# Conditioned two-layer block with feed-forward, bidirectional state-space and gated-MLP phases

A Trainium2 kernel in Tile, and a series of changes to it. Each change is traced through the code, then its result is given.

The kernel carries 512 latent tokens in four 128-row blocks and 256 context tokens in two, through feed-forward phases, a state-space phase `ssd` of eight groups and a gated MLP. `split` cuts each large matmul operand into a rounded high part and its residual, and three matmuls per product accumulate in PSUM. TensorE multiplies and transposes, ScalarE evaluates activations and copies high parts, VectorE and GpSimd do the elementwise work, and the sync queue loads weights. Tiles come from tagged pools with fixed slot counts, among them four `ps` and four `pb` banks, three `ja` and two `ub` slots and a rotating ring of `w` and `w2` slots; the tile framework orders conflicting accesses of different engines with semaphores. The second half of a normalisation, which transposes rows into feature-major operands, can be kept as a closure in `posts` and popped later.

## The inputs

The reference program's inputs, by name, type and shape:

~~~text
x: float32 [1, 512, 1024]
c: float32 [1, 1024]
ctx: float32 [1, 256, 1024]
c_ctx: float32 [1024]
ada_w: float32 [2, 1024, 9216]
ada_b: float32 [2, 9216]
norm_g: float32 [2, 6, 1024]
ffn_w_in: float32 [2, 2, 1024, 5632]
ffn_w_out: float32 [2, 2, 2816, 1024]
ssd_w_in: float32 [1, 1024, 6208]
ssd_conv_w: float32 [1, 5, 4096]
ssd_conv_b: float32 [1, 4096]
ssd_dt_bias: float32 [1, 2, 32]
ssd_A_log: float32 [1, 2, 32]
ssd_D: float32 [1, 32]
ssd_norm_g: float32 [1, 2048]
ssd_w_out: float32 [1, 2048, 1024]
gm_w_in: float32 [1, 1024, 4096]
gm_v_g: float32 [1, 2048]
gm_v_b: float32 [1, 2048]
gm_w_s: float32 [1, 8, 128, 128]
gm_b_s: float32 [1, 8, 128]
gm_w_out: float32 [1, 2048, 1024]
~~~

## The kernel

This version passes the check below. Parts that the changes do not touch are left out, as marked.

~~~python
import math
from contextlib import ExitStack, contextmanager
from itertools import chain, cycle, repeat
import concourse.bass as bass
import concourse.tile as tile
from concourse import mybir
F32 = mybir.dt.float32
F32R = mybir.dt.float32r
AF = mybir.ActivationFunctionType
ALU = mybir.AluOpType
PSUM = bass.MemoryType.PSUM
DRAM = bass.MemoryType.DRAM
D = 1024
SEQ = 512
CTX = 256
KC = 8
NT = 4
NTC = 2
FF = 2816
NFP = FF // 128
EPS = 1e-6
NG = 8
def f32(ap):
    return ap.bitcast(F32)
def build(tc, I, out, upto=99):
    nc = tc.nc
    es = ExitStack()
    V, S, G, T, Q = nc.vector, nc.scalar, nc.gpsimd, nc.tensor, nc.sync
    def pool(name, bufs=1, space=None, stack=None, side="left"):
        kw = {"side": side} if space is None else {"space": space}
        if space is not DRAM:
            kw["reuse_waits"] = "tile"
        return (stack or es).enter_context(tc.tile_pool(name=name, bufs=bufs, **kw))
# ... lines 34 to 41 left out
    def nm(s):
        cnt[0] += 1
        return f"{s}_{cnt[0]}"
    def ps_tile(tag="ps", bufs=4):
        return psp.tile([128, 512], F32, tag=tag, name=nm("ps"), bufs=bufs)
    chp = pool("chp")
    def ja(shape=(128, 1024)):
        return chp.tile(list(shape), F32, tag="ja", name=nm("ja"), bufs=3)
    def ub(shape=(128, 1024)):
        return chp.tile(list(shape), F32, tag="ub", name=nm("ub"), bufs=2)
    def sm(n=1):
        return smp.tile([128, n], F32, tag=f"sm{n}", name=nm("sm"), bufs=12)
    NW = 8
    ring = [None]
    def extra_w(p, n, first=()):
        ring[0] = chain(first, cycle([(wp, "w", NW)] * NW + [(p, "w2", n)] * n))
    def w_tile(shape=(128, 1024)):
        p, tag, n = next(ring[0])
        return p.tile(list(shape), F32R, tag=tag, name=nm("w"), bufs=n)
    raws = [None]
    def extra_raw(p, n):
        raws[0] = cycle([(rawp, "raw", 3)] * 3 + [(p, "raw2", n)] * n)
    extra_raw(None, 0)
    def raw_tile(shape=(128, 1024)):
        p, tag, n = next(raws[0])
        return p.tile(list(shape), F32, tag=tag, name=nm("raw"), bufs=n)
    def split(src, h, l, eng=None):
        S.copy(out=h, in_=src)
        (eng or V).tensor_tensor(out=l, in0=src, in1=f32(h), op=ALU.subtract)
    def load_w(dram, shape=(128, 1024), eng=None):
        r = raw_tile(shape)
        Q.dma_start(out=r, in_=dram)
        h, l = w_tile(shape), w_tile(shape)
        split(r, h, l, eng)
        return h, l
    def mm(o, a, b, start, stop):
        T.matmul(o, a, b, start=start, stop=stop)
    sc = const.tile([128, D], F32, name="sc")
    Q.dma_start(out=sc, in_=I["c"].to_broadcast([128, D]))
    S.activation(sc, sc, AF.Silu)
    ident = const.tile([128, 128], F32, name="ident")
    S.dma_start(out=ident, in_=I["consts"][:, :128])
    cols = const.tile([128, 240], F32, name="cols")
# ... lines 85 to 87 left out
    neghalf = const.tile([128, 2], F32, name="neghalf")
# ... lines 89 to 91 left out
    def load_x(src, stack):
        xp = pool(nm("xp"), stack=stack, side="right")
        ts = [xp.tile([128, D], F32, tag=f"x{t}", name=nm("x")) for t in range(NT)]
        for t in range(NT):
            Q.dma_start(out=ts[t], in_=src[t])
        return ts
    mods = const.tile([128, 2, 72], F32, name="mods")
    modc = const.tile([128, 40], F32, name="modc")
    pre = const.tile([128, 2, 3, 2, 8], F32, name="pre")
    prec = const.tile([128, 2, 2, 8], F32, name="prec")
    gates = const.tile([128, 8], F32, name="gates")
    gcol = const.tile([128, 8], F32, name="gcol")
    uh = up.tile([128, KC, SEQ], F32R, name="uh")
    ul = up.tile([128, KC, SEQ], F32R, name="ul")
# ... lines 106 to 121 left out
    def fin_mod(l, m, md, dst):
        a = md[:, m * 8:m * 8 + 8]
        s = m // 3
        b = ada_b[:, l, m * 8:m * 8 + 8]
        if m % 3 == 0:
            V.tensor_tensor(out=dst[:, 1, :], in0=a, in1=b, op=ALU.add)
        elif m % 3 == 1:
            V.scalar_tensor_tensor(out=a, in0=a, scalar=1.0, in1=b, op0=ALU.add, op1=ALU.add)
            V.tensor_tensor(out=dst[:, 0, :], in0=a, in1=norm_g[:, l, 2 * s, :], op=ALU.mult)
        else:
            V.tensor_tensor(out=a, in0=a, in1=b, op=ALU.add)
    bgq = [(0, f) for f in range(16, 72)] + [(1, f) for f in range(72)]
    bgpos = [0]
    def bg(n):
        for _ in range(n):
            if bgpos[0] < len(bgq):
                ada_tile(*bgq[bgpos[0]])
                bgpos[0] += 1
    def bg_until(l, m):
        while bgpos[0] + 16 < l * 72 + m * 8 + 8:
            bg(1)
    def gg_row(l, s, md, weight):
        m = 3 * s + 2
        gsb = smp.tile([128, 8], F32, tag="gsb", name=nm("gsb"), bufs=2)
        V.scalar_tensor_tensor(out=gsb, in0=md[:, m * 8:m * 8 + 8], scalar=weight * 32.0,
                               in1=norm_g[:, l, 2 * s + 1, :], op0=ALU.mult, op1=ALU.mult)
        pt = ps_tile()
        T.transpose(out=pt[:8, :128], in_=gsb, identity=ident)
        g8 = smp.tile([8, 128], F32, tag="g8", name=nm("g8"), bufs=2)
        V.tensor_copy(g8, pt[:8, :128])
        d = drp.tile([1, D], F32, name=nm("ggd"))
        Q.dma_start(out=d.rearrange("o (a b) -> (o a) b", a=8), in_=g8)
        row = chp.tile([128, D], F32, tag="row", name=nm("row"), bufs=1)
        Q.dma_start(out=row, in_=d.to_broadcast([128, D]))
        return row
    def post_norm(ps2, x, row, y_extra=None):
        junk = ja()
        ss = sm(2)
        for h in range(2):
            S.activation(junk[:, h * 512:(h + 1) * 512], ps2[h], AF.Square, accum_out=ss[:, h:h + 1])
        v = sm(2)
        G.tensor_tensor(out=v[:, 0:1], in0=ss[:, 0:1], in1=epsd, op=ALU.add)
        G.tensor_tensor(out=v[:, 1:2], in0=v[:, 0:1], in1=ss[:, 1:2], op=ALU.add)
        r = sm()
        G.tensor_tensor(out=r, in0=v[:, 1:2], in1=nhalf, op=ALU.pow)
        for h in range(2):
            hs = slice(h * 512, (h + 1) * 512)
            V.scalar_tensor_tensor(out=junk[:, hs], in0=ps2[h], scalar=r, in1=row[:, hs],
                                   op0=ALU.mult, op1=ALU.mult)
        V.tensor_tensor(out=x, in0=x, in1=junk, op=ALU.add)
        return junk
    def pre_norm(x, ab, dh, dl, t, xr=None):
        xr = ja() if xr is None else xr
        ss, v, r = sm(), sm(), sm()
        S.activation(xr, x, AF.Square, accum_out=ss)
        G.tensor_tensor(out=v, in0=ss, in1=epsd, op=ALU.add)
        G.tensor_tensor(out=r, in0=v, in1=nhalf, op=ALU.pow)
        V.tensor_scalar(xr, x, r, 32.0, op0=ALU.mult, op1=ALU.mult)
        return lambda: to_features(xr, ab, dh, dl, t)
    def to_features(xr, ab, dh, dl, t):
        u = ub((128, KC, 128))
        for q in range(2):
# ... lines 184 to 187 left out
            for k in range(4):
                kk = q * 4 + k
                pk = pt[:, k * 128:(k + 1) * 128]
                if k % 2:
                    V.tensor_scalar(u[:, kk, :], pk, ab[:, 0, kk:kk + 1], ab[:, 1, kk:kk + 1],
                                    op0=ALU.mult, op1=ALU.add)
                else:
                    S.activation(u[:, kk, :], pk, AF.Identity, scale=ab[:, 0, kk:kk + 1], bias=ab[:, 1, kk:kk + 1])
        ts = slice(t * 128, (t + 1) * 128)
# ... lines 197 to 201 left out
    def behind(on):
        with ExitStack() as st:
            for i in lasts if on else ():
                st.enter_context(tc.issue_after(i))
            yield
    def fm_mm(ps, w, uhh, ull, lo, hi):
        wh, wl = w
        wh3, wl3 = (z.rearrange("p (k m) -> p k m", k=KC) for z in (wh, wl))
        for k in range(KC):
            mm(ps, wh3[:, k], uhh[:, k, lo:hi], k == 0, False)
            mm(ps, wh3[:, k], ull[:, k, lo:hi], False, False)
            mm(ps, wl3[:, k], uhh[:, k, lo:hi], False, k == KC - 1)
    posts = []
    def out_gen(src, nch, wdram, toks, post, tail=4, bgn=0, spilled=False, banks=None, inter=None, now=99, slots=None):
        nt = len(toks)
        ps = [[ps_tile(banks or ("pb" if h else "ps")) for h in range(2)] for _ in toks]
        t0, ntok = toks[0] * 128, nt * 128
        def prep_h(cp):
            hh, hl = w_tile((128, 2, ntok)), w_tile((128, 2, ntok))
            if spilled and cp not in spilled:
                hs = raw_tile((128, 2, ntok))
                Q.dma_start(out=hs, in_=src[cp][:, :, t0:t0 + ntok])
            else:
                hs = src[cp][:, :, t0:t0 + ntok]
            split(hs, hh, hl)
            return hh, hl
        def mms(c, w, hx, t):
            (wh, wl), (hh, hl) = w, hx
            i = c % 2
            ts = slice(t * 128, (t + 1) * 128)
            first, last = c == 0, c == nch - 1
            for h in range(2):
                hs = slice(h * 512, (h + 1) * 512)
                mm(ps[t][h], hh[:, i, ts], wh[:, hs], first, False)
                mm(ps[t][h], hh[:, i, ts], wl[:, hs], False, False)
                mm(ps[t][h], hl[:, i, ts], wh[:, hs], False, last)
        held, pend = [], []
        for cp in range(nch // 2):
            if slots and 2 * cp == nch - tail:
                ring[0] = chain(slots, ring[0])
            hx = prep_h(cp)
            for i in range(2):
                c = 2 * cp + i
                w = load_w(wdram[c])
                if c >= nch - tail:
                    held.append((c, w, hx))
                    continue
                for t in range(nt):
                    mms(c, w, hx, t)
                if inter and c % 3 == 2:
                    inter.pop(0)()
                yield
            if 2 * cp < nch - tail:
                bg(bgn)
        for t in range(nt):
            for a in held:
                mms(*a, t)
            pend.append(post(toks[t], ps[t]))
            if 0 < t <= now and pend[0]:
                pend.pop(0)()
        posts.extend(z for z in pend if z)
    def out_phase(*a, **k):
        for _ in out_gen(*a, **k):
            pass
    def ffn_in(wdram, uhh, ull, ntok, fpool, bgn, nhalf_pairs=2, inter=None, start=None):
        hts = []
        box = [None]
        half = ntok // 2
        def fin(f, pg, pu):
            nb = 1024 // ntok
            if f % nb == 0:
                box[0] = fpool.tile([128, nb, ntok], F32, tag="hT", name=nm("hT"), bufs=11)
            if f % 2 == 0:
                hts.append(box[0][:, f % nb:f % nb + 2, :])
            sil = fpool.tile([128, ntok], F32, tag="sil", name=nm("sil"), bufs=2)
            S.activation(sil, pg[:, :ntok], AF.Silu)
            V.tensor_tensor(out=hts[-1][:, f % 2, :], in0=pu[:, :ntok], in1=sil, op=ALU.mult)
        first = []
        if start:
            nhalf_pairs = len(start)
            for f, (pg, pu) in enumerate(start):
                fin(f, pg, pu)
        for f in range(0 if start else nhalf_pairs):
            first.append((load_w(wdram[2 * f]), load_w(wdram[2 * f + 1]), ps_tile(), ps_tile("pb")))
            for j in range(2):
                fm_mm(first[f][2 + j][:, :half], first[f][j], uhh, ull, 0, half)
                if posts and f + j:
                    posts.pop(0)()
        while posts and not inter:
            posts.pop(0)()
        for f in range(len(first)):
            for j in range(2):
                fm_mm(first[f][2 + j][:, half:ntok], first[f][j], uhh, ull, half, ntok)
            fin(f, *first[f][2:])
        for f in range(nhalf_pairs, NFP):
            with behind(first and f < nhalf_pairs + 2):
                pp = []
                for j in range(2):
                    w = load_w(wdram[2 * f + j])
                    p = ps_tile("pb" if j else "ps")
                    fm_mm(p[:, :ntok], w, uhh, ull, 0, ntok)
                    pp.append(p)
                fin(f, *pp)
                bg(bgn)
            if inter:
                inter.pop(0)()
        return hts
    ucstk = ExitStack()
    ucp = pool("ucp", stack=ucstk, side="right")
    uch = ucp.tile([128, KC, CTX], F32R, name="uch")
    ucl = ucp.tile([128, KC, CTX], F32R, name="ucl")
    xsp = [drp.tile([128, D], F32, name=f"xsp{t}") for t in range(NT)]
# ... lines 314 to 316 left out
    def dump():
        for t in range(NT):
            Q.dma_start(out=out[t * 128:(t + 1) * 128, :], in_=xt[t])
        done[0] = True
    def ssd(ph, posts):
# ... lines 322 to 324 left out
        cw = sp.tile([128, 32, 6], F32, name="cw")
        Q.dma_start(out=cw, in_=I["conv"].rearrange("p (a b) -> p a b", a=32))
        hcol = sp.tile([64, 2], F32, name="hcol")
        Q.dma_start(out=hcol, in_=I["hcol"])
        ngc = sp.tile([128, 16], F32, name="ngc")
        Q.dma_start(out=ngc, in_=I["ssd_ng"])
        drow = sp.tile([128, 32], F32, name="drow")
        Q.dma_start(out=drow, in_=I["ssd_D"].to_broadcast([128, 32]))
        mk = sp.tile([128, 5, 128], F32R, name="mk")
        mr_ = ja((128, 5, 128))
        Q.dma_start(out=mr_, in_=I["consts"].rearrange("p (a b) -> p a b", a=6)[:, 1:, :])
        S.copy(out=mk, in_=mr_)
        mle, mge, mgt, mlt, mone = (mk[:, i, :] for i in range(5))
        le, ge = f32(mle), f32(mge)
        eps256 = sp.tile([128, 1], F32, name="eps256")
        V.memset(eps256, EPS * 256)
        acol = sp.tile([64, 1], F32, name="acol")
        S.activation(acol, hcol[:, 1:2], AF.Exp)
        V.tensor_scalar(acol, acol, -1.0, None, op0=ALU.mult)
        def tl(shape, tag, bufs, dt=F32):
            return sp.tile(list(shape), dt, tag=tag, name=nm(tag), bufs=bufs)
        r = raw_tile((128, KC, 64))
        Q.dma_start(out=r, in_=I["ssd_wdt"].rearrange("p (k m) -> p k m", k=KC))
        wdh, wdl = w_tile((128, KC, 64)), w_tile((128, KC, 64))
        split(r, wdh, wdl)
        def steps_mm(hh, ll, n):
            ps = ps_tile()
            for k in range(KC):
                mm(ps[:64, :n], wdh[:, k], hh[:, k, :], k == 0, False)
                mm(ps[:64, :n], wdh[:, k], ll[:, k, :], False, False)
                mm(ps[:64, :n], wdl[:, k], hh[:, k, :], False, k == KC - 1)
            return ps
        def steps(ps, n, full):
            ncn = n // 128
            z0, z1, w0, w1 = (tl((128, SEQ), t, b)[:64, :n] for t, b in (("ex", 5), ("ex", 5), ("wm", 2), ("wm", 2)))
            V.tensor_scalar(z0, ps[:64, :n], hcol[:, 0:1], None, op0=ALU.add)
            V.scalar_tensor_tensor(out=z1, in0=z0, scalar=-1.0, in1=z0, op0=ALU.mult, op1=ALU.min)
            S.activation(z1, z1, AF.Exp)
            V.tensor_scalar(w0, z1, 2.0, None, op0=ALU.add)
            V.reciprocal(out=w0, in_=w0)
            V.tensor_tensor(out=z1, in0=z1, in1=w0, op=ALU.mult)
            V.tensor_tensor(out=w0, in0=z1, in1=z1, op=ALU.mult)
            V.tensor_scalar(w1, w0, 1.0 / 17, None, op0=ALU.mult)
            for d in (15, 13, 11, 9, 7, 5, 3):
                V.scalar_tensor_tensor(out=w1, in0=w1, scalar=1.0 / d, in1=w0, op0=ALU.add, op1=ALU.mult)
            V.scalar_tensor_tensor(out=w1, in0=w1, scalar=1.0, in1=z1, op0=ALU.add, op1=ALU.mult)
            V.tensor_scalar(z0, z0, 0.0, None, op0=ALU.max)
            V.scalar_tensor_tensor(out=z0, in0=w1, scalar=2.0, in1=z0, op0=ALU.mult, op1=ALU.add)
            V.tensor_scalar(z1, z0, acol, None, op0=ALU.mult)
            pt = ps_tile("pb")
            for c in range(ncn):
                T.transpose(out=pt[:, c * 64:c * 64 + 64], in_=z0[:, c * 128:(c + 1) * 128], identity=ident[:64, :64])
                T.transpose(out=pt[:, 256 + c * 64:320 + c * 64], in_=z1[:, c * 128:(c + 1) * 128],
                            identity=ident[:64, :64])
            f = "x" if full else "c"
            dt = tl((128, 2, ncn, 32), "dt" + f, 1)
            da = ub((128, 2, ncn, 32))
            S.copy(out=dt.rearrange("p a c h -> p c a h"),
                   in_=pt[:, :ncn * 64].rearrange("p (c a h) -> p c a h", c=ncn, a=2))
            S.copy(out=da.rearrange("p a c h -> p c a h"),
                   in_=pt[:, 256:256 + ncn * 64].rearrange("p (c a h) -> p c a h", c=ncn, a=2))
            dah = tl((128, 2, ncn, 32), "dah" + f, 1, F32R)
            dal = tl((128, 2, ncn, 32), "dal" + f, 1, F32R)
            split(da, dah, dal)
            m = ncn * 32
            p1, p2 = ps_tile("pb"), ps_tile("pb")
            def cum(o, mask, a):
                mm(o, mask, dah[:, a].rearrange("p c h -> p (c h)"), True, False)
                mm(o, mask, dal[:, a].rearrange("p c h -> p (c h)"), False, True)
            cum(p1[:, 0:m], mgt, 0)
            cum(p1[:, m:2 * m], mlt, 1)
            cum(p2[:, 0:m], mone, 0)
            cum(p2[:, m:2 * m], mone, 1)
            dec = tl((128, 2, ncn, 32), "dec" + f, 1)
            cd = tl((128, 2, ncn, 32), "cd" + f, 1)
            fl = "p a c h -> p (a c h)"
            ed = None
            if full:
                cum(p1[:, 2 * m:3 * m], mle, 0)
                cum(p1[:, 3 * m:4 * m], mge, 1)
                ed = tl((128, 2, ncn, 32), "ed" + f, 1)
                S.activation(ed.rearrange(fl), p1[:, 2 * m:4 * m], AF.Exp)
            S.activation(dec.rearrange(fl), p1[:, :2 * m], AF.Exp)
            S.activation(cd.rearrange(fl), p2[:, :2 * m], AF.Exp)
            V.tensor_tensor(out=dec, in0=dec, in1=dt, op=ALU.mult)
            return dict(dt=dt, dah=dah, dal=dal, dec=dec, cd=cd, ed=ed)
        def conv(ps, n, j, dst):
            acc = tl((128, SEQ), "acc", 2)[:, :n]
            S.activation(acc, ps[:, :n], AF.Copy, scale=cw[:, j, 2:3])
            for k in (1, 3, 0, 4):
                sh = k - 2
                lo, hi = max(0, -sh), min(n, n - sh)
                V.scalar_tensor_tensor(out=acc[:, lo:hi], in0=ps[:, lo + sh:hi + sh], scalar=cw[:, j, k:k + 1],
                                       in1=acc[:, lo:hi], op0=ALU.mult, op1=ALU.add)
            S.activation(dst, acc, AF.Silu, bias=cw[:, j, 5:6])
        def token_major(xa, xb, B, c):
            cs = slice(c * 128, (c + 1) * 128)
            pt = ps_tile("pb")
            for i, z in enumerate((xa, xb, B)):
                T.transpose(out=pt[:, i * 128:(i + 1) * 128], in_=z[:, cs], identity=ident)
            tok = tl((128, 384), "tok", 6)
            S.copy(out=tok, in_=pt[:, :384])
            return tok
        def hb(ap):
            return ap[:, :, None].to_broadcast([128, 4, 64])
        def v4(ap):
            return ap.rearrange("p (h q) -> p h q", h=4)
        def state(tok, st, c, g, dirs):
            gs = slice(4 * g, 4 * g + 4)
            xs = tl((128, 2, 256), "xs", 2)
            for d in dirs:
                V.tensor_tensor(out=v4(xs[:, d]), in0=v4(tok[:, :256]), in1=hb(st["dec"][:, d, c, gs]), op=ALU.mult)
            ps = ps_tile("pb")
            if len(dirs) == 2:
                mm(ps, tok[:, 256:384], xs.rearrange("p a b -> p (a b)"), True, True)
            else:
                mm(ps[:, dirs[0] * 256:dirs[0] * 256 + 256], tok[:, 256:384], xs[:, dirs[0]], True, True)
            return ps
        def step(dst, h, st, d, c, g, ps):
            gs = slice(4 * g, 4 * g + 4)
            V.tensor_tensor(out=v4(dst), in0=v4(h), in1=hb(st["cd"][:, d, c, gs]), op=ALU.mult)
            V.tensor_tensor(out=dst, in0=dst, in1=ps[:, d * 256:d * 256 + 256], op=ALU.add)
        WL = (G, V, V, V, V, G)
        class Grp:
            pass
        def stage_a(g):
            o = Grp()
            o.g = g
            o.cv, o.cvc, o.ex, o.pc, o.y, o.tok, o.sb = [None] * 4, [], [], {}, {}, {}, {}
            yield o
            wz = [load_w(I["ssd_z"][g, i], eng=WL[4 + i]) for i in range(2)]
            o.zs = ja((128, NT, 256))
            for tp in range(2):
                p = ps_tile()
                for ti in range(2):
                    t = 2 * tp + ti
                    ts = slice(t * 128, (t + 1) * 128)
                    q = p[:, ti * 256:ti * 256 + 256]
                    for k in range(KC):
                        zh, zl = (z.rearrange("p (k m) -> p k m", k=4)[:, k % 4] for z in wz[k // 4])
                        mm(q, uh[:, k, ts], zh, k == 0, False)
                        mm(q, uh[:, k, ts], zl, False, False)
                        mm(q, ul[:, k, ts], zh, False, k == KC - 1)
                S.activation(o.zs[:, 2 * tp:2 * tp + 2, :], p.rearrange("p (a b) -> p a b", a=2), AF.Silu)
                yield
            for j in (3, 0, 1, 2):
                w = load_w(I["ssd_w"][g, j], eng=WL[j])
                p = ps_tile()
                fm_mm(p, w, uh, ul, 0, SEQ)
                d = tl((128, SEQ), "cv" if j < 2 else "bc", 3 if j < 2 else 4)
                conv(p, SEQ, 4 * g + j, d)
                o.cv[j] = d
                if j < 3:
                    yield
                    p = ps_tile()
                    fm_mm(p[:, :CTX], w, uch, ucl, 0, CTX)
                    d = tl((128, CTX), "cvc", 3)
                    conv(p, CTX, 4 * g + j, d)
                    o.cvc.append(d)
                yield
        def decay(o, c):
            gs = slice(4 * o.g, 4 * o.g + 4)
            pe = ps_tile("pb")
            n = 0
            for d, (ml, mr) in enumerate(((mgt, le), (mlt, ge))):
                for part in ("dah", "dal"):
                    R = tl((128, 4, 128), "R", 4, F32R)
                    G.tensor_tensor(out=R, in0=mr[:, None, :].to_broadcast([128, 4, 128]),
                                    in1=f32(sx[part][:, d, c, gs])[:, :, None].to_broadcast([128, 4, 128]),
                                    op=ALU.mult)
                    mm(pe, ml, R.rearrange("p h i -> p (h i)"), n == 0, n == 3)
                    n += 1
            ex = tl((128, 4, 128), "ex", 5)
            S.activation(ex.rearrange("p h i -> p (h i)"), pe, AF.Exp)
            o.ex.append(ex)
        def ctx_tok(o):
            o.tks = [token_major(*o.cvc, c) for c in range(NTC)]
        def ctx_states(o):
            g = o.g
            hst_ = [ub((128, 2, 2, 256)) for _ in range(2)]
            def hst(c, d=None):
                a = hst_[c // 2][:, c % 2]
                return a.rearrange("p a b -> p (a b)") if d is None else a[:, d]
            o.hst = hst
            pss = [state(o.tks[c], sc_, c, g, (0, 1)) for c in range(NTC)]
            step(hst(0, 0), pss[0][:, :256], sc_, 0, 1, g, pss[1])
            step(hst(3, 1), pss[1][:, 256:], sc_, 1, 0, g, pss[0])
            o.yt = tl((128, 2, SEQ), "yt", 2)
        def lat_tok(o, c):
            o.tok[c] = token_major(o.cv[0], o.cv[1], o.cv[2], c)
        def lat_states(o, c):
            g, hst = o.g, o.hst
            dirs = (0,) if c == 0 else ((1,) if c == 3 else (0, 1))
            sb = o.sb[c] = state(o.tok[c], sx, c, g, dirs)
            if c == 3:
                step(hst(2, 1), hst(3, 1), sx, 1, 3, g, sb)
                return
            step(hst(c + 1, 0), hst(c, 0), sx, 0, c, g, sb)
            if c == 2:
                step(hst(1, 1), hst(2, 1), sx, 1, 2, g, sb)
                step(hst(0, 1), hst(1, 1), sx, 1, 1, g, o.sb[1])
        def s1(o, c):
            g = o.g
            cs = slice(c * 128, (c + 1) * 128)
            gs = slice(4 * g, 4 * g + 4)
            ex = o.ex[c]
            w1 = tl((128, 4, 128), "wm", 2)
            G.tensor_tensor(out=w1, in0=le[:, None, :].to_broadcast([128, 4, 128]),
                            in1=sx["dt"][:, 0, c, gs][:, :, None].to_broadcast([128, 4, 128]), op=ALU.mult)
            for h in range(4):
                V.scalar_tensor_tensor(out=w1[:, h], in0=ge, scalar=sx["dt"][:, 1, c, 4 * g + h:4 * g + h + 1],
                                       in1=w1[:, h], op0=ALU.mult, op1=ALU.add)
            pc = ps_tile("pb")
            mm(pc[:, 256:384], o.cv[2][:, cs], o.cv[3][:, cs], True, True)
            V.tensor_tensor(out=ex, in0=ex, in1=w1, op=ALU.mult)
            V.tensor_tensor(out=ex, in0=ex, in1=pc[:, None, 256:384].to_broadcast([128, 4, 128]), op=ALU.mult)
            o.pc[c] = pc
        def s2(o, c):
            g, tok, pd, ex = o.g, o.tok[c], o.pc[c], o.ex[c]
            cs = slice(c * 128, (c + 1) * 128)
            gs = slice(4 * g, 4 * g + 4)
            for h in range(4):
                mm(pd[:, h * 64:h * 64 + 64], ex[:, h, :], tok[:, h * 64:h * 64 + 64], True, True)
            po = ps_tile("pb")
            mm(po, o.cv[3][:, cs], o.hst(c), True, True)
            y1, y2 = tl((128, 256), "y", 6), tl((128, 256), "y", 6)
            y3 = tl((128, 256), "y3", 1)
            G.tensor_tensor(out=v4(y3), in0=v4(tok[:, :256]), in1=hb(drow[:, gs]), op=ALU.mult)
            V.tensor_tensor(out=v4(y1), in0=v4(po[:, :256]), in1=hb(sx["ed"][:, 0, c, gs]), op=ALU.mult)
            V.tensor_tensor(out=v4(y2), in0=v4(po[:, 256:]), in1=hb(sx["ed"][:, 1, c, gs]), op=ALU.mult)
            V.tensor_tensor(out=y1, in0=y1, in1=y2, op=ALU.add)
            V.tensor_tensor(out=y1, in0=y1, in1=pd[:, :256], op=ALU.add)
            V.tensor_tensor(out=y1, in0=y1, in1=y3, op=ALU.add)
            V.tensor_tensor(out=y1, in0=y1, in1=o.zs[:, c], op=ALU.mult)
            ss, v, rr = sm(), sm(), sm()
            S.activation(y2, y1, AF.Square, accum_out=ss)
            G.tensor_tensor(out=v, in0=ss, in1=eps256, op=ALU.add)
            G.tensor_tensor(out=rr, in0=v, in1=nhalf, op=ALU.pow)
            V.tensor_scalar(y1, y1, rr, 16.0, op0=ALU.mult, op1=ALU.mult)
            o.y[c] = y1
        def s3(o, c):
            cs = slice(c * 128, (c + 1) * 128)
            y1 = o.y[c]
            pt = ps_tile("pb")
            for i in range(2):
                T.transpose(out=pt[:, i * 128:i * 128 + 128], in_=y1[:, i * 128:i * 128 + 128], identity=ident)
            for i in range(2):
                S.activation(o.yt[:, i, cs], pt[:, i * 128:i * 128 + 128], AF.Copy,
                             scale=ngc[:, 2 * o.g + i:2 * o.g + i + 1])
        yts = [drp.tile([128, 2, SEQ], F32, name=nm("yts")) for _ in range(NG)]
        def group(o, fill, n, p):
# ... lines 576 to 578 left out
            fill()
            if p:
                s2(p, 3)
            ctx_tok(o)
            fill()
            ctx_states(o)
            if n:
                decay(n, 0)
            lat_tok(o, 0)
            lat_tok(o, 3)
            fill()
            if p:
                finish(p)
            lat_states(o, 0)
            lat_states(o, 3)
            lat_tok(o, 1)
            lat_tok(o, 2)
            s1(o, 0)
            fill()
            lat_states(o, 1)
            lat_states(o, 2)
            s1(o, 1)
            fill()
            s2(o, 0)
            s1(o, 2)
            if n:
                decay(n, 1)
            fill()
            s2(o, 1)
            s1(o, 3)
            fill()
            s3(o, 0)
            s2(o, 2)
            if n:
                decay(n, 2)
            fill()
            s3(o, 1)
            if n:
                decay(n, 3)
        def finish(o):
            s3(o, 3)
            Q.dma_start(out=yts[o.g], in_=o.yt)
        px = steps_mm(uh, ul, SEQ)
        gen = stage_a(0)
        o = next(gen)
        next(gen)
        sx = steps(px, SEQ, True)
        posts.pop(0)()
        next(gen)
        posts.pop(0)()
        next(gen)
        sc_ = steps(steps_mm(uch, ucl, CTX), CTX, False)
        for c in range(NT):
            decay(o, c)
        for _ in gen:
            pass
        bg_until(0, 5)
        row = gg_row(0, 1, mods[:, 0], 1.0)
        def post1(t, ps2):
            return pre_norm(xt[t], pre[:, 0, 2], uh, ul, t, post_norm(ps2, xt[t], row))
        def out_proj(o):
            n1 = 12
            ps = [[ps_tile("ps") for h in range(2)] for t in range(2)]
            def prep_h(cp, lo, hi):
                shape = (128, 2, hi - lo)
                hh, hl = w_tile(shape), w_tile(shape)
                if cp == o.g:
                    hs = o.yt
                else:
                    hs = raw_tile(shape)
                    Q.dma_start(out=hs, in_=yts[cp][:, :, lo:hi])
                split(hs, hh, hl)
                return hh, hl
            def mms(c, w, hx, t, off, first, last):
                (wh, wl), (hh, hl) = w, hx
                i, ts = c % 2, slice(t * 128 - off, t * 128 - off + 128)
                for h in range(2):
                    hs = slice(h * 512, (h + 1) * 512)
                    mm(ps[t][h], hh[:, i, ts], wh[:, hs], c == first, False)
                    mm(ps[t][h], hh[:, i, ts], wl[:, hs], False, False)
                    mm(ps[t][h], hl[:, i, ts], wh[:, hs], False, c == last)
# ... lines 660 to 667 left out
            for c in range(n1, 16):
                if c % 2 == 0:
                    hx = prep_h(c // 2, 0, SEQ)
                w = load_w(I["ssd_out"][c])
                for t in range(NT):
                    mms(c, w, hx, t, 0, 0 if t < 2 else n1, 15 if t < 2 else n1 - 1)
            yield
            pend = [post1(t, ps[t]) for t in (0, 1)]
            held = []
            for c in range(n1):
                if c == n1 - 6:
                    ring[0] = repeat((sw, "w2", 18))
                if c % 2 == 0:
                    hx = prep_h(c // 2, 256, SEQ)
                w = load_w(I["ssd_out"][c])
                if c >= n1 - 6:
                    held.append((c, w, hx))
                    continue
                for t in (2, 3):
                    mms(c, w, hx, t, 256, n1, n1 - 1)
                if c in (2, 4):
                    pend.pop(0)()
            for t in (2, 3):
                for a in held:
                    mms(*a, t, 256, n1, n1 - 1)
                posts.append(post1(t, ps[t]))
        prev = None
        for g in range(NG):
# ... lines 696 to 706 left out
                def fill():
                    next(og)
# ... lines 709 to 725 left out
    def first_pairs(fpool, scc):
        def slot():
            return fpool.tile([128, D], F32, tag="hT", name=nm("st"), bufs=11)
        def ada(f):
            r = slot()
            Q.dma_start(out=r, in_=I["ada"][0, f])
            return r
# ... lines 733 to 735 left out
        for t in range(NT):
# ... lines 737 to 741 left out
            V.tensor_scalar(z, xt[t], r, 32.0, op0=ALU.mult, op1=ALU.mult)
            xr.append(z)
        acc = [ps_tile("pb" if f % 2 else "ps") for f in range(6)]
        m0, p0 = mods[:, 0], pre[:, 0, 0]
        for k in range(KC):
            at = a0 if k == 0 else [ada(8 + k), ada(k)]
            for f, r in zip((8 + k, k), at):
                V.tensor_tensor_reduce(out=ub(), in0=r, in1=sc, op0=ALU.mult, op1=ALU.add, scale=1.0,
# ... lines 750 to 752 left out
            a = m0[:, 8 + k:9 + k]
            gs, sh = p0[:, 0, k:k + 1], p0[:, 1, k:k + 1]
            V.scalar_tensor_tensor(out=a, in0=a, scalar=1.0, in1=ada_b[:, 0, 8 + k:9 + k], op0=ALU.add, op1=ALU.add)
            V.tensor_tensor(out=gs, in0=a, in1=norm_g[:, 0, 0, k:k + 1], op=ALU.mult)
            V.tensor_tensor(out=sh, in0=m0[:, k:k + 1], in1=ada_b[:, 0, k:k + 1], op=ALU.add)
            rw = raw_tile((128, 768))
            Q.dma_start(out=rw, in_=I["ffn_in0"][k])
            wh, wl = w_tile((128, 768)), w_tile((128, 768))
            split(rw, wh, wl)
            pt = ps_tile("pb" if k % 2 else "ps")
            for t in range(NT):
                T.transpose(out=pt[:, t * 128:(t + 1) * 128], in_=xr[t][:, k * 128:(k + 1) * 128], identity=ident)
            u = ja((128, SEQ))
            V.tensor_scalar(u, pt, gs, sh, op0=ALU.mult, op1=ALU.add)
            split(u, uh[:, k], ul[:, k])
            for f in range(6):
# ... lines 769 to 775 left out
    with ExitStack() as ph:
        cp_ = pool("ctxp", stack=ph)
        extra_w(cp_, 3)
        fpool = pool("ffn", stack=ph)
        scc = cp_.tile([128, D], F32, name="scc")
        S.dma_start(out=scc, in_=I["c_ctx"].to_broadcast([128, D]))
        S.activation(scc, scc, AF.Silu)
        scc_box[0] = scc
        first = first_pairs(fpool, scc)
        hts = ffn_in(I["ffn_in"][0], uh, ul, SEQ, fpool, 2, start=first)
        bg_until(0, 4)
        row = gg_row(0, 0, mods[:, 0], 0.5)
        for t in range(NTC):
            x = ja()
            Q.dma_start(out=x, in_=I["ctx"][t * 128:(t + 1) * 128, :])
            pre_norm(x, prec[:, 0], uch, ucl, t)()
        def post0(t, ps2):
            j = post_norm(ps2, xt[t], row)
            Q.dma_start(out=xsp[t], in_=xt[t])
            return pre_norm(xt[t], pre[:, 0, 1], uh, ul, t, j)
        out_phase(hts, NFP, I["ffn_out"][0], range(NT), post0, tail=2, bgn=1, now=1)
        hts = ffn_in(I["ffn_in"][0], uch, ucl, CTX, fpool, 0, 0, posts)
        xstk.close()
        ctx_t = [ub() for _ in range(NTC)]
        for t in range(NTC):
            Q.dma_start(out=ctx_t[t], in_=I["ctx"][t * 128:(t + 1) * 128, :])
        rowc = gg_row(0, 0, modc, 0.5)
        def postc(t, ps2):
            return pre_norm(ctx_t[t], prec[:, 1], uch, ucl, t, post_norm(ps2, ctx_t[t], rowc))
        out_phase(hts, NFP, I["ffn_out"][0], range(NTC), postc, tail=4, now=0,
                  slots=[(fpool, "hT", 11)] * 9 + [(cp_, "w2", 3)] * 3)
    with ExitStack() as ph:
        ssd(ph, posts)
    def ffn(l, s, nxt, last=False):
        with ExitStack() as ph:
            fpool = pool(nm("ffn"), stack=ph)
            extra_w(fpool, 8)
            hts = ffn_in(I["ffn_in"][2 * l + s // 2], uh, ul, SEQ, fpool, 2)
            bg_until(l, 3 * s + 2)
            if nxt is not None:
                bg_until(nxt[0], 3 * nxt[1] + 1)
            row = gg_row(l, s, mods[:, l], 0.5)
            def post(t, ps2):
                j = post_norm(ps2, xt[t], row)
                if nxt is not None:
                    return pre_norm(xt[t], pre[:, nxt[0], nxt[1]], uh, ul, t, j)
                if last:
                    Q.dma_start(out=out[t * 128:(t + 1) * 128, :], in_=xt[t])
            hs, w2 = (fpool, "hT", 11), (fpool, "w2", 8)
            out_phase(hts, NFP, I["ffn_out"][2 * l + s // 2], range(NT), post, tail=6, bgn=1, now=2,
                      slots=[hs] * 8 + [w2] * 8 + [hs] * 2)
    def gmlp():
        with ExitStack() as ph:
# ... lines 829 to 832 left out
            def tl(shape, tag, bufs, dt=F32):
                return gp.tile(list(shape), dt, tag=tag, name=nm(tag), bufs=bufs)
            wst = tl((128, NG, 128), "wst", 1)
            Q.dma_start(out=wst, in_=I["gm_ws"].rearrange("p (g i) -> p g i", g=NG))
            bsr = tl((128, NG, 128), "bsr", 1)
            Q.dma_start(out=bsr, in_=I["gm_bs"].to_broadcast([128, D]).rearrange("p (g i) -> p g i", g=NG))
            gv = tl((128, NT, 2 * D), "gv", 1)
            epsl = tl((128, 1), "epsl", 1)
            V.memset(epsl, EPS * 2048)
            sums = tl((128, NT, 4), "sums", 1)
            for fb in range(4):
                ps = [ps_tile("pb" if (fb if fb else t) % 2 else "ps") for t in range(NT)]
                wk = [None] * 4
                for ts4, kp in [(x, k) for x in (((0, 1), (2, 3)) if fb == 0 else (range(NT),)) for k in range(4)]:
                    if wk[kp] is None:
                        wk[kp] = load_w(I["gm_v"][fb, kp])
                    if kp == 0 and ts4[0] == 2:
                        while posts:
                            posts.pop(0)()
                    wh, wl = wk[kp]
                    for i in range(2):
                        k = 2 * kp + i
                        a, b = wh[:, i * 512:(i + 1) * 512], wl[:, i * 512:(i + 1) * 512]
                        for t in ts4:
# ... lines 857 to 859 left out
                            mm(ps[t], ul[:, k, ts], a, False, k == KC - 1)
                    if kp in (0, 2) and fb == 0 and ts4[0] == 0:
                        posts.pop(0)()
                for t in range(NT):
                    S.activation(gv[:, t, fb * 512:(fb + 1) * 512], ps[t], AF.Gelu_apprx_tanh,
# ... lines 865 to 892 left out
            for f in range(16):
# ... lines 894 to 901 left out
                if f % 2 == 0:
                    hts.append(hp.tile([128, 2, SEQ], F32, tag="hT", name=nm("hT"), bufs=8))
# ... lines 904 to 910 left out
            row = gg_row(1, 1, mods[:, 1], 1.0)
            def post(t, ps2):
                return pre_norm(xt[t], pre[:, 1, 2], uh, ul, t, post_norm(ps2, xt[t], row))
            main.close()
# ... lines 915 to 926 left out
def consts():
    import numpy as np
    i = np.arange(128)
    t, j = i[:, None], i[None, :]
    m = [t == j, t <= j, t >= j, t > j, t < j, t >= 0 * j]
    return np.concatenate([np.broadcast_to(z, (128, 128)) for z in m], 1).astype(np.float32)
def layout(inputs):
    import numpy as np
    A = {k: np.asarray(v) for k, v in inputs.items()}
    c = np.ascontiguousarray
    R = {}
# ... lines 938 to 978 left out
def program(arrays, upto=99):
    import concourse.bacc as _bacc
    nc = _bacc.Bacc("TRN2", target_bir_lowering=False, num_devices=1)
    I = {k: nc.dram_tensor(f"in_{k}", v.shape, mybir.dt.from_np(v.dtype), kind="ExternalInput").ap()
         for k, v in arrays.items()}
    out = nc.dram_tensor("out_0", (SEQ, D), F32, kind="ExternalOutput").ap()
    with tile.TileContext(nc) as tc:
        build(tc, I, out, upto)
    return nc
def kernel(**inputs):
    from concourse.bass_utils import run_bass_kernel_spmd
    arrays = layout(inputs)
    nc = program(arrays)
    r = run_bass_kernel_spmd(nc, [{f"in_{k}": v for k, v in arrays.items()}], core_ids=[0])
    return r.results[0]["out_0"].reshape(1, SEQ, D)
~~~

## The check

Each version is built for the chip and then run in the instruction-level simulator with its race detector on. The run must end, and the outputs must be finite and agree with the reference within bounds. A version can fail by a data race (a PSUM bank conflict among them), a semaphore race, a deadlock, NaN or inf, wrong values, a read of memory that it has not written, or a refusal by the build. The simulator fills memory that was never written with NaN and refuses most reads of bytes that still belong to an earlier tile. Tile gives a tile its slot at its first write; tiles of one tag take their slots in the order in which the code first writes them, while other ready work may be reordered; a deadlock over slots is found when the kernel is built.

## Change 1, to the kernel above

~~~diff
--- before.py
+++ after.py
@@ -433,7 +433,7 @@
             gs = slice(4 * g, 4 * g + 4)
             xs = tl((128, 2, 256), "xs", 2)
             for d in dirs:
-                V.tensor_tensor(out=v4(xs[:, d]), in0=v4(tok[:, :256]), in1=hb(st["dec"][:, d, c, gs]), op=ALU.mult)
+                G.tensor_tensor(out=v4(xs[:, d]), in0=v4(tok[:, :256]), in1=hb(st["dec"][:, d, c, gs]), op=ALU.mult)
             ps = ps_tile("pb")
             if len(dirs) == 2:
                 mm(ps, tok[:, 256:384], xs.rearrange("p a b -> p (a b)"), True, True)
@@ -444,7 +444,7 @@
             gs = slice(4 * g, 4 * g + 4)
             V.tensor_tensor(out=v4(dst), in0=v4(h), in1=hb(st["cd"][:, d, c, gs]), op=ALU.mult)
             V.tensor_tensor(out=dst, in0=dst, in1=ps[:, d * 256:d * 256 + 256], op=ALU.add)
-        WL = (G, V, V, V, V, G)
+        WL = (G, V, G, V, V, G)
         class Grp:
             pass
         def stage_a(g):
~~~

The change issues the `dec` multiply in `state` and the weight split for `j == 2` in `stage_a` on the GpSimd engine instead of the Vector engine. Two things are to be checked: whether every operand of the moved instructions lies in SBUF, and whether the matmuls that read `xs` and the low half of `w` run only after the GpSimd writes have landed.

In `state`, `tok` is filled by `S.copy(out=tok, in_=pt[:, :384])`, and `tok`, `xs` and `st["dec"]` are all `tl` tiles of `sp`, the pool that also takes DMA loads such as `cw`. The form equals that of `y3` in `s2`, which `G` already computes. In `split`, the subtract reads the DMA-loaded raw tile and `f32(h)` and writes `l`; `WL[0]` already sends this to `G`. The Trainium skill, page "PSUM — Partial Sum Buffer", bars GpSimd from PSUM. The PSUM operand `ps` in `step` is still read by `V`, so every moved operand lies in SBUF.

Each `d` in `dirs` writes `xs[:, d]`, and the matmul reads exactly the written halves. `fm_mm` reads the low half as `wl3`. The tile framework tracks both as read-after-write and makes TensorE wait on the GpSimd instruction's semaphore. The Trainium skill, page "GPSIMD Engine Reference", has an instruction complete only when all eight cores' writes have landed. A third `xs` waits for one of two slots, which a matmul releases.

Verdict: it passes the check.

Result: the version passed the check.

## Change 2, to the kernel above

~~~diff
--- before.py
+++ after.py
@@ -802,8 +802,7 @@
         rowc = gg_row(0, 0, modc, 0.5)
         def postc(t, ps2):
             return pre_norm(ctx_t[t], prec[:, 1], uch, ucl, t, post_norm(ps2, ctx_t[t], rowc))
-        out_phase(hts, NFP, I["ffn_out"][0], range(NTC), postc, tail=4, now=0,
-                  slots=[(fpool, "hT", 11)] * 9 + [(cp_, "w2", 3)] * 3)
+        out_phase(hts, NFP, I["ffn_out"][0], range(NTC), postc, tail=2, now=0)
     with ExitStack() as ph:
         ssd(ph, posts)
     def ffn(l, s, nxt, last=False):
~~~

The change shortens the held tail of the context `out_phase` from four chunks to two and drops its `slots` list, so that its weights come from the ordinary ring alone. Two things are to be checked: whether the held `w_tile` tiles leave `w` and `w2` slots for every tile first written before their release, and whether both `postc` closures still reach `posts` before `ssd` pops them.

`NFP` is 22, so with `tail=2` chunks 20 and 21 are held, which is one `cp`. `prep_h` draws two `w_tile` tiles and each `load_w` two more, six in all. `extra_w(cp_, 3)` makes the ring a cycle of eight `w` and three `w2` entries, so six consecutive draws take at most six `w` and three `w2` slots. Tiles of chunks below 20 are released by their own matmuls, which read nothing held. After chunk 21 `out_gen` draws no weight tile; the held `mms` need only the two `ps` and two `pb` banks taken at its start. The six are released without any further slot, and later draws merely wait for that.

The earlier latent `out_phase` leaves three closures in `posts`. The context `ffn_in` receives `posts` as `inter` and pops one per `f`, so they are gone. With `now=0` the test `0 < t <= now` never holds, `pend` keeps both lambdas that `postc` returns, and `posts.extend` adds them. `ssd` pops two before `steps_mm(uch, ucl, CTX)`.

Verdict: it passes the check.

Result: the version passed the check.

## Change 3, to the kernel above

~~~diff
--- before.py
+++ after.py
@@ -256,10 +256,15 @@
         for t in range(nt):
             for a in held:
                 mms(*a, t)
-            pend.append(post(toks[t], ps[t]))
-            if 0 < t <= now and pend[0]:
-                pend.pop(0)()
-        posts.extend(z for z in pend if z)
+            if now:
+                pend.append(post(toks[t], ps[t]))
+                if 0 < t <= now and pend[0]:
+                    pend.pop(0)()
+            else:
+                posts.append(lambda t=t: pend.append(post(toks[t], ps[t])))
+                posts.append(lambda: pend.pop(0)())
+        if now:
+            posts.extend(z for z in pend if z)
     def out_phase(*a, **k):
         for _ in out_gen(*a, **k):
             pass
~~~

With `now` equal to 0, `out_gen` now appends both the call of `post` and the call of the closure it returns to `posts`, two entries per token block. Two things are to be checked: whether the `ub` slots of `ctx_t` are free when `steps` first writes `da`, and whether the pops in `ssd` write both blocks of `uch` and `ucl` before `steps_mm(uch, ucl, CTX)`.

`ub` has two slots and `ctx_t` takes both. `steps(px, SEQ, True)` writes `da`, a `ub` tile, before the first pop. That pop runs `post` for block 0, which needs a `ja` slot and no `ub` slot, so it proceeds and frees `ctx_t[0]` for `da`. The other slot stays with `ctx_t[1]`.

`posts` holds four entries and the two pops in `ssd` spend both on block 0. Block 1 of `uch` is stale at `steps_mm(uch, ucl, CTX)`, a wrong-value fault, but the build meets the slots first.

The next printed pops stand in `ffn_in`, behind `ssd`. In group 0, `hst_[0]` takes the circulating `ub` slot and `step(hst(3, 1), ...)` waits for that of `ctx_t[1]`. Every `o.hst(c)` needs `hst(3, 1)`, so no `s2` finishes and group 0's `o.zs` keeps its `ja` slot. Eight `o.zs` cannot pass three slots, so block 1's `junk`, a later `ja` tile, is never written and `ctx_t[1]` never read. `rowc` likewise blocks the single `row` slot that `gg_row(0, 1, mods[:, 0], 1.0)` needs. The circle is closed.

Verdict: it deadlocks.

Result: the version deadlocked.

~~~text
DeadlockException: Deadlock detected!
Tile row_938_5526 (needed by I-5527, InstDMACopy from kernel.py::155) is waiting for a slot of tag 'row' of pool 'chp' (bufs=1); all of that tag's slots are held by row_724_4406.
Tile R_1048_6091 (needed by I-6092, InstTensorTensor from kernel.py::497) is waiting for a slot of tag 'R' of pool 'ssd' (bufs=4); all of that tag's slots are held by R_1016_5943, R_1017_5946, R_1018_5949, R_1019_5952.
Tile ub_959_5693 (needed by I-5706, InstTensorTensor from kernel.py::450) is waiting for a slot of tag 'ub' of pool 'chp' (bufs=2); all of that tag's slots are held by ub_719_4395, ub_958_5692.
Tile wm_1164_6677 (needed by I-6678, InstTensorTensor from kernel.py::537) is waiting for a slot of tag 'wm' of pool 'ssd' (bufs=2); all of that tag's slots are held by wm_1131_6524, wm_1146_6596.
[cut]
~~~

## Change 4, to the kernel above

~~~diff
--- before.py
+++ after.py
@@ -597,12 +597,14 @@
             fill()
             lat_states(o, 1)
             lat_states(o, 2)
+            if n:
+                decay(n, 1)
             s1(o, 1)
             fill()
             s2(o, 0)
             s1(o, 2)
             if n:
-                decay(n, 1)
+                decay(n, 2)
             fill()
             s2(o, 1)
             s1(o, 3)
~~~

In `group`, the change places a `decay(n, 1)` call before `s1(o, 1)` and a `decay(n, 2)` call where `decay(n, 1)` stood after `s1(o, 2)`. Two things are to be checked: whether the five `ex` slots cover all tiles live at each `decay` call, and whether entry `c` of the list `o.ex` is the decay tile of chunk `c` when `s1` and `s2` read it.

`ex` has five slots. At the new `decay(n, 1)` the four tiles of `o` still await their `s2`, and `decay(n, 0)` holds the fifth. The sixth tile's `S.activation` therefore waits until the matmuls of `s2(o, 0)` have read `o.ex[0]`. At the `decay(n, 2)` behind `s1(o, 2)` the same wait falls on `s2(o, 1)`. Neither `s2` reads a tile of `n`, so the slot count costs time and no tile is overwritten early.

`decay` ends with `o.ex.append(ex)`, so an entry's index is the rank of the call, not its `c`. For `n` the calls are now chunks 0, 1, 2, then the unchanged `decay(n, 2)` behind `s2(o, 2)`, then `decay(n, 3)`: five entries for chunks 0, 1, 2, 2, 3. When `n` becomes `o`, `s1` and `s2` with `c` equal to 3 read `o.ex[3]`, the second copy of chunk 2; index 4 is never read. Group 0, filled by `for c in range(NT): decay(o, c)`, is right. Every later group mixes rows 384 to 511 with the decays of rows 256 to 383, which gives finite, wrong values.

Verdict: it gives wrong values.

Result: the version gave wrong values.

~~~text
output 0 (1, 512, 1024): relative error 2.143e-01 (under 2e-2 is asked for); farthest at (0, 488, 303): 5.199127674102783 for -0.9770975708961487
~~~

## Change 5, on top of change 2

~~~diff
--- before.py
+++ after.py
@@ -256,10 +256,15 @@
         for t in range(nt):
             for a in held:
                 mms(*a, t)
-            pend.append(post(toks[t], ps[t]))
-            if 0 < t <= now and pend[0]:
-                pend.pop(0)()
-        posts.extend(z for z in pend if z)
+            if now:
+                pend.append(post(toks[t], ps[t]))
+                if 0 < t <= now and pend[0]:
+                    pend.pop(0)()
+            else:
+                posts.append(lambda t=t: pend.append(post(toks[t], ps[t])))
+                posts.append(lambda: pend.pop(0)())
+        if now:
+            posts.extend(z for z in pend if z)
     def out_phase(*a, **k):
         for _ in out_gen(*a, **k):
             pass
@@ -356,7 +361,9 @@
             return ps
         def steps(ps, n, full):
             ncn = n // 128
-            z0, z1, w0, w1 = (tl((128, SEQ), t, b)[:64, :n] for t, b in (("ex", 5), ("ex", 5), ("wm", 2), ("wm", 2)))
+            z = ja((128, 2, SEQ))
+            w = ja((128, 2, SEQ))
+            z0, z1, w0, w1 = z[:64, 0, :n], z[:64, 1, :n], w[:64, 0, :n], w[:64, 1, :n]
             V.tensor_scalar(z0, ps[:64, :n], hcol[:, 0:1], None, op0=ALU.add)
             V.scalar_tensor_tensor(out=z1, in0=z0, scalar=-1.0, in1=z0, op0=ALU.mult, op1=ALU.min)
             S.activation(z1, z1, AF.Exp)
@@ -622,11 +629,10 @@
         gen = stage_a(0)
         o = next(gen)
         next(gen)
+        while posts:
+            posts.pop(0)()
+        next(gen)
         sx = steps(px, SEQ, True)
-        posts.pop(0)()
-        next(gen)
-        posts.pop(0)()
-        next(gen)
         sc_ = steps(steps_mm(uch, ucl, CTX), CTX, False)
         for c in range(NT):
             decay(o, c)
~~~

The change defers `post` itself into `posts` when `now` is 0, takes the scratch of `steps` from `ja`, and empties `posts` before `steps` runs. Two things are to be checked: whether the three `ja` slots suffice for `o.zs`, the `post_norm` junk, `z` and `w`, and whether the four `ps` banks suffice for the undrained `out_gen` tiles, `px` and the tile of `stage_a`.

In `ssd` the `ja` tiles are written in the order `mr_`, `o.zs`, two `junk` tiles, then `z` and `w` of each `steps` call. `mr_` ends with `S.copy(out=mk, in_=mr_)`. `o.zs` keeps one slot into group 0's `s2`. All readers of both `junk` tiles are traced inside `while posts:`, before `z`, and none needs `z`. The last readers of `z` are the transposes and that of `w` is the update of `z0` from `w1`, both within the same call. So each pair passes its two slots to the next: one plus two is three.

The undrained `out_gen` tiles hold two `ps` and two `pb` banks. `px` is the third `ps` tile and `p` of `stage_a` the fourth; `S.activation` empties `p` into `o.zs`. The first and third entries of `posts` run `post_norm`, which drains the other two without taking a bank. Only `px` then stays, until `z0` reads it.

All four entries run in order, so the readers of `ctx_t` and `rowc` and the writers of both context blocks precede `da`, `gg_row` and `steps_mm(uch, ucl, CTX)`.

Verdict: it passes the check.

Result: the version passed the check.

## Change 6, on top of change 5

~~~diff
--- before.py
+++ after.py
@@ -361,9 +361,7 @@
             return ps
         def steps(ps, n, full):
             ncn = n // 128
-            z = ja((128, 2, SEQ))
-            w = ja((128, 2, SEQ))
-            z0, z1, w0, w1 = z[:64, 0, :n], z[:64, 1, :n], w[:64, 0, :n], w[:64, 1, :n]
+            z0, z1, w0, w1 = (tl((128, SEQ), t, b)[:64, :n] for t, b in (("ex", 5), ("ex", 5), ("wm", 2), ("wm", 2)))
             V.tensor_scalar(z0, ps[:64, :n], hcol[:, 0:1], None, op0=ALU.add)
             V.scalar_tensor_tensor(out=z1, in0=z0, scalar=-1.0, in1=z0, op0=ALU.mult, op1=ALU.min)
             S.activation(z1, z1, AF.Exp)
~~~

The change returns the scratch views of `steps` from two `ja` tiles to two `ex` and two `wm` tiles, and keeps the emptying of `posts` before `steps`. Two things are to be checked: whether the `ex` tiles of both `steps` calls are released before the `decay` calls need their slots, and whether the two `wm` slots are free at each first write in `steps` and `s1`.

`ex` has five slots, each of 512 floats per partition for both the `(128, SEQ)` and the `(128, 4, 128)` shape. The first writes run `z0`, `z1` of the latent `steps`, `z0`, `z1` of the context one, then four tiles from `decay(o, c)`. The last readers of `z0` and `z1` are the transposes into `pt`, a `pb` tile, and they need no later `ex` tile. The first `decay` takes the fifth slot and the other three take slots those transposes release. Four tiles of `o` and one from `decay(n, 0)` then make five.

`wm` has two slots. The series reads `w0`, and the last update of `z0` reads `w1`, both on VectorE within the call; the context call waits for those and then takes the same slots. In `s1`, `w1` ends with `V.tensor_tensor(out=ex, in0=ex, in1=w1, op=ALU.mult)`, and `ex` comes from `decay`, which holds no `wm` tile. Each slot comes back.

`while posts:` runs all four entries first, so `ctx_t` has no readers left when `da` needs `ub`, and both context blocks are written before `steps_mm(uch, ucl, CTX)`.

Verdict: it passes the check.

Result: the version passed the check.

## Change 7, to the kernel above

~~~diff
--- before.py
+++ after.py
@@ -622,11 +622,10 @@
         gen = stage_a(0)
         o = next(gen)
         next(gen)
+        while posts:
+            posts.pop(0)()
+        next(gen)
         sx = steps(px, SEQ, True)
-        posts.pop(0)()
-        next(gen)
-        posts.pop(0)()
-        next(gen)
         sc_ = steps(steps_mm(uch, ucl, CTX), CTX, False)
         for c in range(NT):
             decay(o, c)
~~~

The change empties `posts` and advances `gen` once before `steps(px, SEQ, True)`, in place of the pops and two advances that followed it. Two things are to be checked: whether `px` can keep its `ps` bank until `steps` while `stage_a` and `to_features` take theirs, and whether both blocks of `uch` and `ucl` are written before `steps_mm(uch, ucl, CTX)` reads them.

`px` is one of four `ps` banks, and its only reader is `V.tensor_scalar(z0, ps[:64, :n], ...)` in `steps`. Between them come `p` of `stage_a` twice and the transposes of two closures. The `out_gen` banks were read by `post_norm` within `out_phase`. `S.activation` empties each `p` into `o.zs`, which takes the third `ja` slot beside two `junk` tiles once `mr_` is copied. `to_features` empties its banks into `u`, a `ub` tile; the last reads of `ctx_t` lie in `pre_norm`, already traced, and `da` now stands behind `u`. None of these readers waits for `steps`, so the other three banks keep coming back while `px` stays.

The latent closures were popped by the context `ffn_in` through `inter`. With `now=0`, `pend` adds exactly two closures, for `t` 0 and 1, with `uch` and `ucl` as destinations. `while posts:` runs both before `steps_mm(uch, ucl, CTX)`, and the tile framework makes those matmuls wait for the writes. `for _ in gen:` finishes `stage_a`, so its own reads of `uch` also come later.

Verdict: it passes the check.

Result: the version passed the check.

## Change 8, on top of change 5

~~~diff
--- before.py
+++ after.py
@@ -629,10 +629,11 @@
         gen = stage_a(0)
         o = next(gen)
         next(gen)
-        while posts:
-            posts.pop(0)()
+        sx = steps(px, SEQ, True)
+        posts.pop(0)()
         next(gen)
-        sx = steps(px, SEQ, True)
+        posts.pop(0)()
+        next(gen)
         sc_ = steps(steps_mm(uch, ucl, CTX), CTX, False)
         for c in range(NT):
             decay(o, c)
~~~

The change runs `steps(px, SEQ, True)` before any closure in `posts`, then pops two closures, each followed by an advance of `gen`. Two things are to be checked: whether the pops complete both blocks of `uch` and `ucl` before `steps_mm(uch, ucl, CTX)` reads them, and whether `da` in `steps` can get a `ub` slot while `ctx_t` has readers to come.

In the version it starts from, `posts` holds four entries: `post` and its closure for block 0, then the same for block 1. The two pops spend both on block 0. Block 1 of `uch` and `ucl` is stale at `steps_mm(uch, ucl, CTX)`, a fault of values that only a run would show; the build meets the slots first.

`ub` has two slots, both with `ctx_t`. `da` waits, but the transposes release `z` without `da`, so block 0's `junk` gets a `ja` slot, `post` finishes with `ctx_t[0]`, and `da` proceeds. `ctx_t[1]` keeps its slot, because the next printed pops stand in `ffn_in`, behind `ssd`.

In group 0, `hst_[0]` takes the free `ub` slot and `step(hst(3, 1), ...)` waits for that of `ctx_t[1]`. Every `o.hst(c)` needs it, so no `s2` finishes and group 0's `o.zs` keeps one of three `ja` slots. Eight groups' `o.zs` cannot pass, so block 1's `junk`, behind them in `ja`, is never written and `ctx_t[1]` never released. `rowc`, awaiting the same `post`, also holds the single `row` slot against `gg_row` in `ssd`.

Verdict: it deadlocks.

Result: the version deadlocked.

~~~text
DeadlockException: Deadlock detected!
Tile row_934_5522 (needed by I-5523, InstDMACopy from kernel.py::155) is waiting for a slot of tag 'row' of pool 'chp' (bufs=1); all of that tag's slots are held by row_724_4406.
Tile R_1044_6087 (needed by I-6088, InstTensorTensor from kernel.py::499) is waiting for a slot of tag 'R' of pool 'ssd' (bufs=4); all of that tag's slots are held by R_1012_5939, R_1013_5942, R_1014_5945, R_1015_5948.
Tile ub_955_5689 (needed by I-5702, InstTensorTensor from kernel.py::452) is waiting for a slot of tag 'ub' of pool 'chp' (bufs=2); all of that tag's slots are held by ub_719_4395, ub_954_5688.
Tile wm_1160_6673 (needed by I-6674, InstTensorTensor from kernel.py::539) is waiting for a slot of tag 'wm' of pool 'ssd' (bufs=2); all of that tag's slots are held by wm_1127_6520, wm_1142_6592.
[cut]
~~~
